# Two-layer network with LRU gating, attention and convolutional gated feed-forward

A Trainium2 kernel in Tile, and a series of changes to it. Each change is traced through the code, then its result is given.

The kernel runs two layers over 1280 token columns; matrix products use operands split into float32r halves `hi` and `lo`, and `gemm` issues three matmuls per pair. In `UpProj`, seven block products per output tile (`WHAT`) are summed by the closures from `part` into `p1` and the column ranges gA, gB, vA, vB of `fr`; `conv` then filters `fr` and stores one tile to `ysp`. ScalarE forms the `hi` halves, VectorE and GpSimd the `lo` halves and sums, TensorE the products in eight PSUM banks, and the SP queue issues the loads and stores. SBUF tensors sit at hand-computed offsets and are reused in rings such as `units` and `wslot`. Semaphores are generated from the recorded reads and writes, so the order in which the code issues them decides who waits for whom.

## The inputs

The reference program's inputs, by name, type and shape:

~~~text
x: float32 [1, 1024, 1024]
c: float32 [1, 1024]
ctx: float32 [1, 256, 1024]
c_ctx: float32 [1024]
w_mod: float32 [2, 1024, 6144]
b_mod: float32 [2, 6144]
norm1_g: float32 [2, 1024]
w_in: float32 [2, 1024, 2048]
lru_conv_w: float32 [2, 4, 512]
lru_conv_b: float32 [2, 512]
lru_w_a: float32 [2, 2, 8, 64, 64]
lru_b_a: float32 [2, 2, 512]
lru_w_x: float32 [2, 2, 8, 64, 64]
lru_b_x: float32 [2, 2, 512]
lru_lam: float32 [2, 2, 512]
ga_q_norm_g: float32 [2, 64]
ga_k_norm_g: float32 [2, 64]
wa_sink: float32 [2, 4]
w_out: float32 [2, 1024, 1024]
norm2_g: float32 [2, 1024]
w_up: float32 [2, 1024, 5632]
ffn_conv_w: float32 [2, 3, 5632]
ffn_conv_b: float32 [2, 5632]
w_down: float32 [2, 2816, 1024]
final_norm_g: float32 [1024]
~~~

## The kernel

This version passes the check below. Parts that the changes do not touch are left out, as marked.

~~~python
import math
from contextlib import ExitStack
import numpy as np
import concourse.bass as bass
import concourse.tile as tile
from concourse import mybir
F32 = mybir.dt.float32
F32R = mybir.dt.float32r
BF16 = mybir.dt.bfloat16
AF = mybir.ActivationFunctionType
OP = mybir.AluOpType
AX = mybir.AxisListType
P = 128
D = 1024
KT = D // P
SEQ = 1024
CTX = 256
TOK = SEQ + CTX
DEPTH = 2
HD = 64
DFF = 2816
NH = DFF // P
EPS = 1e-6
CHUNKS = {"c": (0, CTX), "A": (CTX, 512), "B": (CTX + 512, 512), "B0": (CTX + 512, 256), "B1": (CTX + 768, 256)}
PAD = 1288
PC, PL = 2, 260
NROW = 116
O_N1, O_N2, O_CW, O_CB, O_BA, O_BX, O_LAM, O_BM, O_FG = 0, 8, 16, 32, 36, 44, 52, 60, 108
SB0 = 16640
SB_END = 229368
class Region:
    def __init__(self, b, base, size):
        self.b, self.base, self.size, self.at = b, base, size, 0
    def take(self, name, shape, dtype=F32):
        t = self.b.sb(name, shape, dtype, self.base + self.at)
        n = int(np.prod(shape[1:])) * (2 if dtype == BF16 else 4)
        self.at += (n + 31) // 32 * 32
        assert self.at <= self.size, (name, self.at, self.size)
        return t
class UpProj:
    RING = (0, 1, 2, 3, 4, 5, 6)
    def __init__(self, b, l, chunks):
        self.b, self.l = b, l
        self.cs = "c" in chunks
        S = lambda i: b.A0 + 16384 * i
        two = lambda i: [(S(i) + 4096 * k, S(i) + 4096 * k + 2048) for k in range(4)]
        at = {"11": two(0), "21": two(1), "t3": two(2), "t2": two(3), "22": two(7),
              "t1": [(S(6) + 2048 * k, S(5) + 2048 * k) for k in range(4)],
              "t4": [(S(6) + 8192 + 2048 * k, S(5) + 8192 + 2048 * k) for k in range(4)]}
        self.x = {n: [tuple(b.sb("x" + n, [P, 512], F32R, o) for o in os) for os in v] for n, v in at.items()}
        self.f = {n: [b.sb("x" + n, [P, 512], F32, os[1]) for os in v] for n, v in at.items()}
        self.xc = [b.xtile(k, "c") for k in range(KT)]
        self.units = [b.W0 + 4096 * (i - 4) for i in range(10)]
        if not self.cs:
            self.units += [S(4) + 4096 * i for i in range(4)]
        self.u = 4
        self.w = {}
        self.late = []
        self.wup = b.io["w_up"][l].rearrange("(k p) n -> p k n", p=P)
        b.ps_i.pop(self.RING, None)
        o = S(8)
        self.fr = [b.sb("fr", [P, PAD], F32, o + 5152 * j) for j in range(2)]
        self.cv = [b.sb("cv", [P, PAD], F32, o + 5152 * (2 + j)) for j in range(2)]
        self.p1 = [b.sb("p1", [P, 512], F32, o + 5152 * 4 + 2048 * j) for j in range(2)]
    def norm(self, ch):
        b, nc, l = self.b, self.b.nc, self.l
        ahead = self.ahead() if ch == "B" else iter(())
        for k in range(KT):
            b.stats_add(ch, k)
        next(ahead, None)
        y = b.stats_fin(ch)
        next(ahead, None)
        if ch == "c":
            return b.norm_apply(l, 1, ch, self.xc, y)
        c0, n = CHUNKS[ch]
        bc = b.rstd_rows(ch, y)
        for _ in ahead:
            pass
        sh = lambda k: b.mod[l][:, 3, 0, k:k + 1]
        def scaled(t, k):
            b.stt(t, b.h[k][:, c0:c0 + n], b.gs[l][:, 1, 0, k:k + 1], bc, OP.mult, OP.mult)
        def both(name, k, t, s):
            hi, lo = self.x[name][k]
            b.act(hi, t, AF.Identity, bias=s)
            b.stt(lo, t, s, hi.bitcast(F32), OP.add, OP.subtract)
        f = self.f
        if ch == "A":
            for k in range(KT):
                t = f["t1"][k] if k < 4 else f["t4"][k - 4]
                scaled(t, k)
                both("11" if k < 4 else "21", k % 4, t, sh(k))
            return
        d = b.mt[2][:, 16:20]
        nc.vector.tensor_tensor(d, b.mod[l][:, 3, 0, 4:8], b.mod[l][:, 3, 0, 0:4], op=OP.subtract)
        for k in range(4):
            t1, t2, t3, t4, x2 = (f[q][k] for q in ("t1", "t2", "t3", "t4", "22"))
            scaled(t3, k)
            nc.vector.tensor_tensor(t1, t3, t1, op=OP.subtract)
            scaled(x2, k + 4)
            b.stt(t2, x2, sh(k + 4), t1, OP.add, OP.subtract)
            b.stt(t3, x2, d[:, k:k + 1], t3, OP.add, OP.subtract)
            b.stt(t4, t4, sh(k + 4), t2, OP.add, OP.subtract)
            both("22", k, x2, sh(k + 4))
            for t in ("t2", "t3", "t4", "t1"):
                hi, lo = self.x[t][k]
                b.split(hi, lo, f[t][k], pool_lo=t in ("t1", "t4"))
    def unit(self):
        o = self.units[self.u % len(self.units)]
        self.u += 1
        return o
    def load(self, j, z, k0, k1, o):
        t = z * NH + j
        raw = self.b.sb("wr", [P, k1 - k0, P], F32, o)
        self.b.nc.sync.dma_start(raw, self.wup[:, k0:k1, t * P:(t + 1) * P])
        return raw
    def pair(self, k, o, oh):
        return [self.b.sb("w", [P, k, P], F32R, q) for q in (oh, o)]
    def plain(self, j, z):
        k0 = 0 if z == 0 or self.cs else 4
        o = self.unit()
        oh = self.unit() if k0 == 0 else o + 2048
        raw = self.load(j, z, k0, 8, o)
        hi, lo = self.pair(8 - k0, o, oh)
        self.b.split(hi, lo, raw, pool_lo=True)
        for k in range(k0 // 4, 2):
            q = 4 * k - k0
            self.w[j, "gv"[z] + str(k + 1)] = hi[:, q:q + 4], lo[:, q:q + 4]
    def sums_g(self, j):
        o = self.unit()
        self.sg = self.load(j, 0, 0, 8, o), o, self.unit()
    def sums_v(self, j):
        b, nc = self.b, self.b.nc
        o = self.unit()
        v, oh = self.load(j, 1, 0, 8, o), self.unit()
        g, og, ogh = self.sg
        tt = lambda e, out, x, y, op: e.tensor_tensor(out, x, y, op=op)
        tt(nc.vector, v[:, 4:], v[:, :4], v[:, 4:], OP.add)
        tt(nc.gpsimd, v[:, :4], g[:, :4], v[:, :4], OP.subtract)
        tt(nc.vector, g[:, :4], v[:, 4:], g[:, :4], OP.subtract)
        tt(nc.gpsimd, g[:, 4:], g[:, 4:], g[:, :4], OP.subtract)
        for raw, r, h, names in ((g, og, ogh, ("s2", "s4")), (v, o, oh, ("s3", "s1"))):
            hi, lo = self.pair(8, r, h)
            b.split(hi, lo, raw, pool_lo=True)
            for q, n in enumerate(names):
                self.w[j, n] = hi[:, 4 * q:4 * q + 4], lo[:, 4 * q:4 * q + 4]
    def mm(self, j, w, x):
        ps = self.b.bank(self.RING)
        wh, wl = self.w[j, w]
        self.b.gemm(ps, [((wh[:, k], wl[:, k]), self.x[x][k]) for k in range(4)])
        return ps
    def context(self, j, z):
        if not self.cs:
            return lambda: None
        ps = self.b.bank(self.RING)[:, :256]
        self.b.gemm(ps, [((wh[:, k], wl[:, k]), self.xc[4 * q + k])
                         for q in range(2) for wh, wl in (self.w[j, "gv"[z] + str(q + 1)],) for k in range(4)])
        return lambda: self.b.act(self.fr[z][:, PC:PC + 256], ps)
    WHAT = {1: ("g1", "11"), 2: ("g2", "21"), 6: ("s2", "t2"), 3: ("s4", "22"), 7: ("s3", "t3"), 4: ("v2", "t4"),
            5: ("s1", "t1")}
    def part(self, j, n):
        b, nc = self.b, self.b.nc
        w, x = self.WHAT[n]
        ps = b.bank(self.RING)
        wh, wl = self.w[j, w]
        b.gemm(ps, [((wh[:, k], wl[:, k]), self.x[x][k]) for k in range(4)])
        gA, gB = (self.fr[0][:, PL + 512 * i:PL + 512 * i + 512] for i in range(2))
        vA, vB = (self.fr[1][:, PL + 512 * i:PL + 512 * i + 512] for i in range(2))
        u = self.p1[j % 2]
        def take():
            add = lambda out, y: nc.vector.tensor_tensor(out, ps, y, op=OP.add)
            if n == 1:
                b.act(u, ps)
            elif n == 5:
                add(gB, gB)
                add(vB, vB)
            else:
                add(*{2: (gA, u), 6: (u, u), 3: (gB, u), 7: (vB, u), 4: (vA, vB)}[n])
        return take
    def ahead(self):
        for j, n in ((0, 1), (1, 1), (0, 2), (1, 2)):
            self.late.append(self.context(0, n - 1) if self.cs and j else self.part(j, n))
            yield
    def early(self):
        self.plain(0, 0)
        self.plain(0, 1)
        if not self.cs:
            self.plain(1, 0)
    def conv(self, j, z):
        b, fc = self.b, self.b.fcol[self.l]
        a0, a1 = (PC if self.cs else PL), PL + SEQ
        t = z * NH + j
        c, r = self.cv[z], self.fr[z]
        b.act(c[:, a0:a1], r[:, a0:a1], AF.Identity, scale=fc[:, 1, t:t + 1], bias=fc[:, 3, t:t + 1])
        b.stt(c[:, a0:a1], r[:, a0 - 1:a1 - 1], fc[:, 0, t:t + 1], c[:, a0:a1], OP.mult, OP.add)
        b.stt(c[:, a0:a1], r[:, a0 + 1:a1 + 1], fc[:, 2, t:t + 1], c[:, a0:a1], OP.mult, OP.add)
        if z == 0:
            return b.act(c[:, a0:a1], c[:, a0:a1], AF.Silu)
        g = self.cv[0]
        b.nc.vector.tensor_mul(g[:, a0:a1], g[:, a0:a1], c[:, a0:a1])
        b.nc.sync.dma_start(b.ysp[j][:, a0 - PC:a1 - PC], g[:, a0:a1])
    def run(self, fillers):
        b = self.b
        for r in self.fr:
            for p, q in ((0, 2), (258, 260), (1284, 1286)):
                b.nc.gpsimd.memset(r[:, p:q], 0.0)
        def fill(n):
            for _ in range(n):
                next(fillers, None)
        n = 4 if self.cs else 3
        for take in self.late[:n]:
            take()
        for j in range(NH):
            if j == 1:
                for take in self.late[n:]:
                    take()
            if j > (0 if self.cs else 1):
                self.part(j, 1)()
                self.context(j, 0)()
                self.part(j, 2)()
            if j:
                self.plain(j, 1)
            if (self.cs or j) and j < NH - 1:
                self.plain(j + 1, 0)
            if j == 0:
                self.sums_g(0)
                self.sums_v(0)
            if j < NH - 1:
                self.sums_g(j + 1)
            fill(2)
            self.part(j, 6)()
            self.part(j, 3)()
            if 0 < j < NH - 1:
                self.sums_v(j + 1)
            fill(2)
            self.part(j, 7)()
            self.part(j, 4)()
            if j == 0:
                self.sums_v(1)
            else:
                self.context(j, 1)()
            fill(2)
            self.part(j, 5)()
            fill(2)
            self.conv(j, 0)
            self.conv(j, 1)
class Builder:
    def __init__(self, tc, io):
        self.tc, self.nc, self.io = tc, tc.nc, io
        self.n = 0
        self.ps_i = {}
    def sb(self, name, shape, dtype, off):
        self.n += 1
        return self.nc.alloc_sbuf_tensor_at(f"{name}_{self.n}", list(shape), dtype, offset=off).ap()
    def bank(self, ring):
        i = self.ps_i.get(ring, 0)
        self.ps_i[ring] = i + 1
        return self.banks[ring[i % len(ring)]]
    def act(self, out, in_, func=AF.Copy, **kw):
        return self.nc.scalar.activation(out, in_, func, **kw)
    def mm(self, out, lhsT, rhs, start, stop):
        return self.nc.tensor.matmul(out, lhsT, rhs, start=start, stop=stop)
    def tr(self, out, in_, n=P):
        return self.nc.tensor.transpose(out, in_, self.ident[:n, :n])
    def stt(self, out, in0, scalar, in1, op0, op1, eng=None):
        return (eng or self.nc.vector).scalar_tensor_tensor(out, in0, scalar, in1, op0=op0, op1=op1)
    def split(self, hi, lo, src, pool_lo=False):
        self.act(hi, src)
        if pool_lo:
            self.nc.gpsimd.tensor_tensor(lo, src, hi.bitcast(F32), op=OP.subtract)
        else:
            self.nc.vector.tensor_sub(lo, src, hi.bitcast(F32))
    def gemm(self, out, terms):
        n = len(terms) * 3
        i = 0
        for (wh, wl), (xh, xl) in terms:
            for a, b in ((wh, xh), (wh, xl), (wl, xh)):
                self.mm(out, a, b, i == 0, i == n - 1)
                i += 1
    def layout(self):
        at = SB0
        def reg(size):
            nonlocal at
            r = Region(self, at, size)
            at += size
            return r
# ... lines 286 to 294 left out
    def wslot(self, off=None):
        if off is None:
            off = self.W0 + (self.w_i % 6) * 4096
            self.w_i += 1
        return self.sb("w", [P, 1024], F32R, off)
    def rawslot(self):
        t = self.sb("raw", [P, 1024], F32, self.R0 + (self.r_i % 2) * 4096)
        self.r_i += 1
        return t
    def weight(self, src, kk, n, offs=(None, None), pool_lo=True):
        raw = self.rawslot()
        self.nc.sync.dma_start(raw.rearrange("p (k n) -> p k n", k=kk), src)
        hi, lo = self.wslot(offs[0]), self.wslot(offs[1])
        self.split(hi, lo, raw, pool_lo=pool_lo)
        return hi.rearrange("p (k n) -> p k n", k=kk), lo.rearrange("p (k n) -> p k n", k=kk)
    def xtile(self, k, ch):
        if ch == "c":
            t = self.sb("ac", [P, 2, CTX], F32R, self.A0 + (32 + k) * 2048)
            return t[:, 0], t[:, 1]
        i = (0 if ch == "A" else 16) + 2 * k
        return tuple(self.sb("a", [P, 512], F32R, self.A0 + (i + j) * 2048) for j in range(2))
    def xlo(self, k, ch):
        if ch == "c":
            return self.A0 + (32 + k) * 2048 + 1024
        return self.A0 + ((0 if ch == "A" else 16) + 2 * k + 1) * 2048
    def new_x(self, chunks):
        return {ch: [self.xtile(k, ch) for k in range(KT)] for ch in chunks}
    def constants(self):
# ... lines 323 to 370 left out
    def htiles(self):
        return [self.sb("h", [P, TOK], F32, self.H0 + k * 5120) for k in range(KT)]
    def load_rope(self):
        self.rope = self.sb("rope", [P, 8, 2, HD], F32, self.rope_at)
        self.nc.sync.dma_start(self.rope.rearrange("p t a d -> p t (a d)"),
                               self.io["rope"].rearrange("(t p) d -> p t d", p=P))
    def params_early(self):
        nc, io = self.nc, self.io
        craw = self.sb("craw", [16, P], F32, self.X0 + 4096)
        nc.sync.dma_start(craw[0:8], io["c"][0].rearrange("(k p) -> k p", p=P))
        nc.sync.dma_start(craw[8:16], io["c_ctx"].rearrange("(k p) -> k p", p=P))
        ps = self.bank((6,))
        self.tr(ps[:, :16], craw, 16)
        nc.vector.memset(self.cond, 0.0)
        self.act(self.cond[:, :, 0:2], ps[:, :16].rearrange("p (c k) -> p k c", c=2), AF.Silu)
# ... lines 386 to 440 left out
    def mod_step(self, l, step, raw=None):
# ... lines 442 to 464 left out
        if j in (1, 4):
            w = 0 if j == 1 else 1
            g = self.pcol[l][:, (O_N1, O_N2)[w]:(O_N1, O_N2)[w] + 8]
            for c in range(2):
                self.stt(self.gs[l][:, w, c], self.mod[l][:, j, c], 1.0, g, OP.add, OP.mult)
    def mod_rows(self, l, js, width, bufs):
        nc = self.nc
        pc = self.pcol[l]
        todo, raws = [], {}
        for j in js:
            cs = range(2 if j < 2 or l < DEPTH - 1 else 1)
            w = width // len(cs)
            todo += [(j, cs, w, c0, k) for c0 in range(0, D, w) for k in range(KT)]
        def load(i):
            if i >= len(todo):
                return
            j, cs, w, c0, k = todo[i]
            raws[i] = self.sb("mraw", [P, w], F32, bufs[i % len(bufs)])
            nc.sync.dma_start(raws[i], self.io["w_mod"][l][k * P:(k + 1) * P, j * D + c0:j * D + c0 + w])
        for i in range(len(bufs)):
            load(i)
        for i, (j, cs, w, c0, k) in enumerate(todo):
            yield
            raw = raws.pop(i)
            if k == 0:
                acc = [self.sb("macc", [P, w], F32, self.rope_at + 4 * w * c) for c in cs]
            for c in cs:
                col = self.cond[:, k, c:c + 1]
                if k == 0:
                    nc.vector.tensor_scalar(acc[c], raw, col, None, op0=OP.mult)
                else:
                    self.stt(acc[c], raw, col, acc[c], OP.mult, OP.add)
            load(i + len(bufs))
            if k < KT - 1:
                continue
            yield
            yield
            ng = w // P
            ps = self.bank((7,))
            for c in cs:
                for g in range(4):
                    o = (g % ng) * P
                    nc.tensor.matmul(ps[32 * g:32 * g + 32, c * P:(c + 1) * P], self.ones32,
                                     acc[c][:, o:o + P], start=True, stop=True, tile_position=(0, 32 * g))
            s = self.sb("ms", [P, 256], F32, self.rope_at)[:, :P * len(cs)]
            nc.vector.tensor_copy(s, ps[:, :P * len(cs)])
            yield
            ps = self.bank((7,))
            n0 = c0 // P
            for c in cs:
                self.tr(ps[:, c * P:(c + 1) * P], s[:, c * P:(c + 1) * P])
            for c in cs:
                v = ps[:, c * P:(c + 1) * P].rearrange("p (g r) -> p r g", g=4)[:, 0, :ng]
                m = self.mod[l][:, j, c, n0:n0 + ng]
                nc.vector.tensor_tensor(m, v, pc[:, O_BM + 8 * j + n0:O_BM + 8 * j + n0 + ng], op=OP.add)
                if j in (1, 4):
                    q = (O_N1 if j == 1 else O_N2) + n0
                    self.stt(self.gs[l][:, j // 4, c, n0:n0 + ng], m, 1.0, pc[:, q:q + ng], OP.add, OP.mult)
    def mod_fill(self):
        for s in (*range(16, 32), *range(40, 48)):
            self.mod_step(0, s, self.sb("mraw", [P, 1024], F32, self.X0 + 35872) if s < 32 else None)
            yield
    def rstd_from(self, out, v, t):
        nc = self.nc
        self.act(out, v, AF.Sqrt)
        nc.vector.reciprocal(out, out)
        nc.vector.tensor_tensor(t, out, out, op=OP.mult)
        nc.vector.tensor_tensor(t, t, v, op=OP.mult)
        nc.vector.tensor_scalar(t, t, -0.5, 1.5, op0=OP.mult, op1=OP.add)
        nc.vector.tensor_tensor(out, out, t, op=OP.mult)
    def stats_add(self, ch, k):
        nc = self.nc
        c0, n = CHUNKS[ch]
        src = self.h[k][:, c0:c0 + n]
        if k < 2:
            acc = self.sb("acc", [P, n], F32, self.T0 + 2048 * k)
            self.act(acc, src, AF.Square)
            self.acc = [acc] if k == 0 else self.acc + [acc]
        else:
            sq = self.sb("sq", [P, n], F32, self.T0 + 2048 * (2 + k % self.TN))
            self.act(sq, src, AF.Square)
            if k in (3, 5):
                nc.gpsimd.tensor_tensor(self.acc[1], self.acc[1], sq, op=OP.add)
            else:
                nc.vector.tensor_add(self.acc[0], self.acc[0], sq)
            if k == 6:
                nc.vector.tensor_add(self.acc[0], self.acc[0], self.acc[1])
    def stats_fin(self, ch):
        nc = self.nc
        n = CHUNKS[ch][1]
        nb = n // P
        ps = self.bank((6,))
        for b in range(nb):
            self.mm(ps[:, b:b + 1], self.acc[0][:, b * P:(b + 1) * P], self.ones, True, True)
        s = self.small[{"A": 0, "B": 1, "c": 2, "B0": 1, "B1": 2}[ch]]
        v, y, t = s[:, 0:nb], s[:, 8:8 + nb], s[:, 16:16 + nb]
        nc.vector.tensor_scalar(v, ps[:, :nb], 1.0 / D, EPS, op0=OP.mult, op1=OP.add)
        self.rstd_from(y, v, t)
        return y
    def rstd_rows(self, ch, y):
        n = CHUNKS[ch][1]
        bc = self.bank((4, 5))
        for b in range(n // P):
            self.tr(bc[:, b * P:(b + 1) * P], y[:, b:b + 1].to_broadcast([P, P]))
        return bc
    def norm_apply(self, l, w, ch, x, y):
        nc = self.nc
        c0, n = CHUNKS[ch]
        c = 1 if ch == "c" else 0
        bc = self.rstd_rows(ch, y)
        for k in range(KT):
            t = self.sb("nt", [P, n], F32, self.xlo(k, ch))
            sh = self.mod[l][:, 3 * w, c, k:k + 1]
            self.stt(t, self.h[k][:, c0:c0 + n], self.gs[l][:, w, c, k:k + 1], bc[:, :n], OP.mult, OP.mult)
            hi, lo = x[k]
            if k in (2, 5):
                self.act(t, t, AF.Identity, bias=sh)
                self.act(hi, t)
                nc.gpsimd.tensor_tensor(lo, t, hi.bitcast(F32), op=OP.subtract)
                continue
            self.act(hi, t, AF.Identity, bias=sh)
            self.stt(lo, t, sh, hi.bitcast(F32), OP.add, OP.subtract)
    def stats(self, ch):
        for k in range(KT):
            self.stats_add(ch, k)
        return self.stats_fin(ch)
    def norm(self, l, w, ch, x):
        self.norm_apply(l, w, ch, x, self.stats(ch))
# ... lines 593 to 602 left out
    def proj(self, l, i, ch, x, w, ring):
        n = CHUNKS[ch][1]
        ps = self.bank(ring)
        self.gemm(ps[:, :n], [((w[0][:, k], w[1][:, k]), x[ch][k]) for k in range(KT)])
        return i, ch, ps[:, :n]
# ... lines 608 to 616 left out
    def lslot(self, i, w=TOK):
        return self.sb("lru", [P, w], F32, self.X0 + i * 5120 + (32 if i else 0))
    def lru_raw(self, ct):
        if ct not in self.raws:
            r = self.raws[ct] = self.lslot(0, PAD)
            for a, b in ((0, 2), (258, 260), (1284, 1286)):
                self.nc.gpsimd.memset(r[:, a:b], 0.0)
        return self.raws[ct]
    def lru_gate(self, ct):
        if ct not in self.gates:
            self.gates[ct] = self.lslot(2)
        return self.gates[ct]
# ... lines 629 to 639 left out
    def lru(self, l, ct, u):
# ... lines 641 to 643 left out
        for d in range(2):
            j = 4 * d + ct
            A, B, C = (self.lslot(3 + (self.lru_i + q) % 4) for q in range(3))
# ... lines 647 to 669 left out
    def lru_out(self, l, ct):
        nc = self.nc
        c0 = 0 if l < DEPTH - 1 else CTX
        hs = self.hs
        y = self.sb("ya", [P, TOK], F32, self.H0 + ct * 5120)
        nc.vector.tensor_add(y[:, c0:], hs[0][:, c0:], hs[1][:, c0:])
        nc.vector.tensor_mul(y[:, c0:], y[:, c0:], self.gates[ct][:, c0:])
        self.ya[ct] = y
    def lru_weight(self, l, i, pool_lo=True):
        win = self.io["w_in"][l].rearrange("(k p) n -> p k n", p=P)
        c = (i % 2) * 512 + (i // 2) * P
        return self.weight(win[:, :, c:c + P], 8, P, pool_lo=pool_lo)
    def first_weights(self, l):
        return {i: self.lru_weight(l, i, i > 0) for i in range(3)}
    def in_proj(self, l, x, wc, fillers):
        nc, io = self.nc, self.io
        need = l < DEPTH - 1
        win = io["w_in"][l].rearrange("(k p) n -> p k n", p=P)
        self.raws, self.gates, self.ya, self.lru_i = {}, {}, {}, 0
        def save(ks):
            c0 = 0 if need else CTX
            for k in ks:
                nc.sync.dma_start(self.hsp[k][:, c0:], self.h[k][:, c0:])
        save((6, 7))
        self.load_bd(l)
        wp = {}
        def load(grp):
            ex = {1: (self.X0, self.X0 + 35872), 3: (self.X0 + 10240, self.X0 + 14336)}
            wp[grp] = [self.weight(win[:, 4 * q:4 * q + 4, 1024 + 256 * grp:1280 + 256 * grp], 4, 256,
                                   ex[grp] if q and grp in ex else (None, None), pool_lo=grp != 1)
                       for q in range(2)]
# ... lines 701 to 793 left out
    def global_qk(self, l):
        self.RT, self.RN = self.X0 + 30208, 2
        self.rms_heads(l)
        qs = [(self.gq[t // 5][:, t % 5:t % 5 + n], t, n) for t, n in ((2, 2), (4, 1), (5, 2), (7, 2), (9, 1))]
        self.apply_rope([(self.gk[:, 2:6], 2, 4), (self.gk[:, 6:10], 6, 4)], 2)
        self.apply_rope(qs, 4)
# ... lines 800 to 813 left out
    def kv_prep(self, g, K, V, idx):
# ... lines 815 to 817 left out
        KA, KB = (self.sb("K", [P, TOK], F32R, ko + 5120 * j) for j in range(2))
# ... lines 819 to 837 left out
    def tt2(self, dtype=F32R):
        self.t2_i += 1
        return self.sb("t2", [P, 512], dtype, self.TT + 2048 * (self.t2_i % 2))
    def prologue(self, l, kind, g, q, ctxq, unit):
        nc = self.nc
        KA = unit["kv"][0]
        win = kind == "w"
        i = self.u_i % 3
        self.u_i += 1
        qo = self.QQ + 4096 * i if i < 2 else self.H0 + 4 * 5120 if win else self.A0 + 28 * 2048
        QA, QB = (self.sb("Q", [P, 4, P], F32R, qo + 2048 * j) for j in range(2))
        Q = self.gq if kind == "g" else self.wq
        hl = self.tt2().rearrange("p (h b c d) -> p h b c d", h=2, b=2, c=2)
        for b in range(2):
            tt = b if ctxq else 2 + 2 * q + b
            src = Q[tt // 5][:, tt % 5, g * P:(g + 1) * P].rearrange("p (h d) -> p h d", h=2)
            self.act(hl[:, :, b, 0], src, AF.Copy, scale=0.125)
            self.stt(hl[:, :, b, 1], src, 0.125, hl[:, :, b, 0].bitcast(F32), OP.mult, OP.subtract)
        yield
        ps = self.bank((6, 7))
        for h in range(2):
            for b in range(2):
                self.tr(ps[:, (2 * h + b) * P:(2 * h + b + 1) * P],
                        hl[:, h, b].bitcast(F32).rearrange("p c d -> p (c d)"))
        fl = lambda z: z.rearrange("p a b -> p (a b)")
        self.act(fl(QA)[0:64], ps[0:64])
        nc.vector.tensor_copy(fl(QA)[64:128], ps[0:64])
        self.act(fl(QB)[0:64], ps[64:128])
        yield
        mt = self.mt[i]
        nkb = 1 if ctxq else 3 if not win else 2
        for h in range(2):
            for b in range(2):
                u = 2 * h + b
                if ctxq:
                    segs = [(0, CTX, [])]
                elif not win:
                    segs = [(CTX, 512, []), (CTX + 512, 512, []), (0, CTX, [])]
                else:
                    j = 2 * q + b
                    lo, hi = max(j - 1, 0), min(j + 1, 7)
                    mk = []
                    if j > 0:
                        mk.append((0, 3))
                    if j < 7:
                        mk.append(((hi - lo) * P, 0))
                    segs = [(CTX + lo * P, (hi - lo + 1) * P, mk), (0, CTX, [])]
                for s, (c0, n, mk) in enumerate(segs):
                    ps = self.bank((6, 7))
                    self.mm(ps[:, :n], QA[:, u], KA[:, c0:c0 + n], True, not mk)
                    for z, (o, w) in enumerate(mk):
                        self.mm(ps[:, o:o + P], self.identb, self.masks[:, w], False, z == len(mk) - 1)
                    nc.vector.reduce_max(mt[:, 4 * s + u:4 * s + u + 1], ps[:, :n], axis=AX.X)
                yield
        m = mt[:, 0:4]
        for s in range(1, nkb):
            nc.vector.tensor_tensor(m, m, mt[:, 4 * s:4 * s + 4], op=OP.max)
        if win:
            sk = self.sink[l][:, 2 * g:2 * g + 2].unsqueeze(2).to_broadcast([P, 2, 2])
            v = lambda z: z.rearrange("p (h b) -> p h b", h=2)
            nc.vector.tensor_tensor(v(m), v(m), sk, op=OP.max)
            e = mt[:, 12:16]
            nc.vector.tensor_tensor(v(e), sk, v(m), op=OP.subtract)
            self.act(e, e, AF.Exp)
            unit["e"] = e
        mr = self.mr[i]
        nc.vector.tensor_copy(mr[:, :, 0], m)
        nc.vector.tensor_tensor(mr[:, :, 1], m, mr[:, :, 0].bitcast(F32), op=OP.subtract)
        ps = self.bank((6, 7))
        self.tr(ps[0:8, :P], mr.bitcast(F32).rearrange("p u c -> p (u c)"))
        nc.vector.tensor_tensor(QB[64:72], ps[0:8, :P].unsqueeze(1).to_broadcast([8, 4, P]),
                                self.bm[0:8].unsqueeze(2).to_broadcast([8, 4, P]), op=OP.mult)
        unit["Q"] = (QA, QB)
        yield
    def main(self, l, kind, g, q, ctxq, unit, mix, tick):
        nc = self.nc
        KA, KB, Vt = unit["kv"]
        QA, QB = unit["Q"]
        win = kind == "w"
        fl = lambda z: z.rearrange("p a b -> p (a b)")
        kts = [(0, None), (1, None)]
        if not ctxq and not win:
            kts += [(2 + i, None) for i in range(8)]
        elif not ctxq:
            j = 2 * q
            kts += [(2 + j, 1), (3 + j, 2)]
            if j > 0:
                kts.append((1 + j, 0))
            if j + 2 < 8:
                kts.append((4 + j, 3))
        O = self.bank((4, 5))
        late = []
# ... lines 930 to 966 left out
    def finish(self, kind, g, q, ctxq, O, late, mix):
# ... lines 968 to 972 left out
        R = self.sb("R", [P, 256], F32, self.RY)
# ... lines 974 to 986 left out
    def attention_begin(self, l):
# ... lines 988 to 1009 left out
        while self.ready < 1:
            next(self.preps)
    def prep_all(self, l):
        for un in self.units:
            kind, g, q, c = un
            idx = 2 * (kind == "w") + g
            if len(self.kvs) <= idx:
                K, V = (self.gk, self.gv) if kind == "g" else (self.wk, self.wv)
                yield from self.kv_prep(g, K, V, idx)
            unit = {"kv": self.kvs[idx]}
            self.state.append(unit)
            yield from self.prologue(l, kind, g, q, c, unit)
            self.ready += 1
            yield
    def attention(self, l, mix):
        units = self.units
        self.RT, self.RN = self.A0 + 30 * 2048, 2
        side = iter(())
        steps = 9
        def tick(left):
            i = self.cur
            next(side, None)
            if self.ready >= min(i + 3, len(units)):
                return
            need = (i + 2 - self.ready) * steps - self.done
            if i + 2 < len(units) and units[i + 1][:2] != units[i][:2]:
                need += 4
            for _ in range(max(2, -(-need // (left + 1)))):
                if self.ready >= min(i + 3, len(units)):
                    return
                r = self.ready
                with self.tc.high_priority(200):
                    next(self.preps, None)
                self.done = 0 if self.ready > r else self.done + 1
        self.done = 0
        for i, un in enumerate(units):
            self.cur = i
            while self.ready <= i:
                next(self.preps)
                self.done = 0
            self.main(l, *un, self.state[i], mix, tick)
            if i < 4:
                self.mix_lru(l, i, mix)
            if i == 4:
                side = self.load_window(l)
            if i == len(units) // 2 - 3:
                for _ in side:
                    pass
        for _ in self.pend:
            pass
    def mix_lru(self, l, ct, mix):
        for ch in mix:
            c0, n = CHUNKS[ch]
            hi, lo = mix[ch][ct]
            self.split(hi, lo, self.ya[ct][:, c0:c0 + n])
    def load_window(self, l):
# ... lines 1066 to 1079 left out
        for t, n in ((2, 2), (4, 1), (5, 2), (7, 2), (9, 1)):
            self.apply_rope([(self.wq[t // 5][:, t % 5:t % 5 + n], t, n)], 4)
            yield
    def out_proj(self, l, mix, chunks):
        nc, io = self.nc, self.io
        wout = io["w_out"][l].rearrange("(k p) n -> p k n", p=P)
        c0 = 0 if "c" in chunks else CTX
        chunks = [ch for ch in ("c", "A", "B") if ch in chunks]
        self.h = self.htiles()
        for k in range(KT):
            nc.sync.dma_start(self.h[k][:, c0:], self.hsp[k][:, c0:])
        def one(n, ch, w):
            c0, m = CHUNKS[ch]
            ps = self.bank((0, 1, 2, 3))[:, :m]
            self.gemm(ps, [((w[0][:, k], w[1][:, k]), mix[ch][k]) for k in range(KT)])
            hv = self.h[n][:, c0:c0 + m]
            self.stt(hv, ps, self.mod[l][:, 2, 1 if ch == "c" else 0, n:n + 1], hv, OP.mult, OP.add)
        def spill(n):
            nc.sync.dma_start(self.hsp[n][:, c0:], self.h[n][:, c0:])
        rows = iter(())
        for n in range(5):
            w = self.weight(wout[:, :, n * P:(n + 1) * P], 8, P, pool_lo=n > 1)
            if n == 0 and l == 0:
                rows = self.mod_rows(l, (4,), 1024, [self.MS0] + [self.X0 + 2048 * q for q in range(3)])
            for ch in chunks:
                one(n, ch, w)
                next(rows, None)
                next(rows, None)
        for _ in rows:
            pass
        ws = [self.weight(wout[:, :, n * P:(n + 1) * P], 8, P,
                          tuple(self.X0 + 16384 + 4096 * (2 * (n - 5) + j) for j in range(2))) for n in range(5, 8)]
        for n in range(5):
            spill(n)
        up = UpProj(self, l, chunks)
        self.T0, self.TN = self.X0 + 40960, 2
        for ch in chunks:
            for n in range(5, 8):
                one(n, ch, ws[n - 5])
            if ch == "A":
                up.early()
            up.norm(ch)
        for n in range(5, 8):
            spill(n)
        self.T0, self.TN = self.X0 + 30944, 3
        return up
    def down_proj(self, l, chunks):
        nc, io = self.nc, self.io
        cs = "c" in chunks
        a0, a1 = (PC if cs else PL), PL + SEQ
        A, X = self.A0, self.X0
        wspots = (A + 49152, A + 57344, X + 20608, X + 28800, X + 36992, self.W0)
        ys, ws, accs = {}, {}, {}
        def fetch(j):
            o = X + 10304 * (j - 20) if j >= 20 else A + 10304 * (j % 4)
            yh, yl = (self.sb("y", [P, PAD], F32R, o + 5152 * q) for q in range(2))
            raw = self.sb("yr", [P, PAD], F32, o + 5152)
            nc.sync.dma_start(raw[:, a0:a1], self.ysp[j][:, a0 - PC:a1 - PC])
            o = A + 65536 + 8192 * (j - 20) if j >= 20 else wspots[j % 6]
            wh, wl = (self.sb("w", [P, D], F32R, o + 4096 * q) for q in range(2))
            wr = self.sb("wr", [P, D], F32, o + 4096)
            nc.sync.dma_start(wr, io["w_down"][l][j * P:(j + 1) * P, :])
            self.split(wh, wl, wr, pool_lo=True)
            self.split(yh[:, a0:a1], yl[:, a0:a1], raw[:, a0:a1])
            ys[j], ws[j] = (yh, yl), (wh, wl)
        def term(j, n, ch):
            c0, m = CHUNKS[ch]
            p0 = PC if ch == "c" else PL + c0 - CTX
            (wh, wl), (yh, yl) = ws[j], ys[j]
            return (wh[:, n * P:(n + 1) * P], wl[:, n * P:(n + 1) * P]), (yh[:, p0:p0 + m], yl[:, p0:p0 + m])
        def acc(n, ch):
            if ch == "c":
                o = X + 16384 + 1024 * n if n < 4 else A + 41216 + 1024 * (n - 4)
            else:
                o = (A + 65536 if ch == "A" else X) + 2048 * n
            if (n, ch) not in accs:
                accs[n, ch] = self.sb("da", [P, CHUNKS[ch][1]], F32, o)
            return accs[n, ch]
        def group(js, parts, ring, evac):
            for ch in parts:
                c0, m = CHUNKS[ch]
                g = self.mod[l][:, 5, 1 if ch == "c" else 0]
                for n in range(KT):
                    ps = self.bank(ring[ch] if isinstance(ring, dict) else ring)[:, :m]
                    self.gemm(ps, [term(j, n, ch) for j in js])
                    evac(n, ch, ps, g[:, n:n + 1], self.h[n][:, c0:c0 + m])
                yield ch
        def first(n, ch, ps, g, hv):
            self.act(acc(n, ch), ps, AF.Copy, scale=g)
        def add(n, ch, ps, g, hv):
            self.stt(hv, ps, g, hv, OP.mult, OP.add)
        order = ("A", "B", "c") if cs else ("A", "B")
        fetch(0)
        fetch(1)
        self.h = self.htiles()
        for q in range(0, NH - 2, 2):
            fetch(q + 2)
            fetch(q + 3)
            if q == 0:
                for ch in order:
                    c0, m = CHUNKS[ch]
                    for k in range(KT):
                        nc.sync.dma_start(self.h[k][:, c0:c0 + m], self.hsp[k][:, c0:c0 + m])
            for ch in group((q, q + 1), order, (0, 1, 2, 3, 4, 5, 6), first if q == 0 else add):
                if q:
                    continue
                c0, m = CHUNKS[ch]
                for n in range(KT):
                    hv = self.h[n][:, c0:c0 + m]
                    eng = nc.vector if ch == "A" else nc.gpsimd
                    eng.tensor_tensor(hv, hv, acc(n, ch), op=OP.add)
        def last(after):
            ring = {ch: (3, 7) if ch == "c" else (0, 1, 2, 3, 7) for ch in CHUNKS}
            for ch in group((NH - 2, NH - 1), order if cs else ("A", "B0", "B1"), ring, add):
                after(ch)
# ... lines 1195 to 1220 left out
    def build(self, ctx):
        tc, nc, io = self.tc, self.nc, self.io
        pp = ctx.enter_context(tc.tile_pool(name="ps", bufs=1, space=bass.MemoryType.PSUM))
        self.banks = [pp.tile([P, 512], F32, name=f"bank{i}", tag=f"bank{i}") for i in range(8)]
        self.hsp = nc.dram_tensor("h_spill", [KT, P, TOK], F32).ap()
        self.wsp = nc.dram_tensor("w_spill", [2, 10, P, 256], F32).ap()
        self.ysp = nc.dram_tensor("y_spill", [NH, P, PL + SEQ - PC], F32).ap()
# ... lines 1228 to 1240 left out
        for s in range(16):
            next(loads, None)
            next(loads, None)
            if s == 7:
                for _ in loads:
                    pass
            self.mod_step(0, s, self.sb("mraw", [P, 1024], F32, self.X0 + 8704 + 4096 * (s % 5)))
            if s == 8:
                y = self.stats_fin("A")
            if s == 7:
                self.lru_cols(0)
        first = self.first_weights(0)
        x = self.new_x(("A", "B", "c"))
        self.norm_apply(0, 0, "A", x["A"], y)
        self.load_x("B")
        self.norm(0, 0, "B", x["B"])
        self.load_x("c")
        self.norm(0, 0, "c", x["c"])
        self.load_rope()
        for l in range(DEPTH):
            need = l < DEPTH - 1
            chunks = ("A", "B", "c") if need else ("A", "B")
            if l:
                first = self.first_weights(l)
            self.in_proj(l, x, first, self.mod_fill() if l == 0 else iter(()))
            mix = self.new_x(chunks)
            self.attention(l, mix)
            up = self.out_proj(l, mix, chunks)
            fill = self.mod_rows(l + 1, range(6), 512, (self.MS0, self.rope_at + 2048)) if need else iter(())
            up.run(fill)
            for _ in fill:
                pass
            last = self.down_proj(l, chunks)
            if need:
                x = self.new_x(("A", "B", "c"))
                last(lambda ch: self.norm(l + 1, 0, ch, x[ch]))
                self.load_rope()
            else:
                last(lambda ch: self.final(ch))
def host_constants():
    cst = np.zeros((P, 644), np.float32)
# ... lines 1282 to 1296 left out
_INS = ["x", "c", "ctx", "c_ctx", "w_mod", "b_mod", "norm1_g", "w_in", "lru_conv_w", "lru_conv_b", "lru_w_a",
        "lru_b_a", "lru_w_x", "lru_b_x", "lru_lam", "ga_q_norm_g", "ga_k_norm_g", "wa_sink", "w_out", "norm2_g",
        "w_up", "ffn_conv_w", "ffn_conv_b", "w_down", "final_norm_g"]
def kernel(**inputs):
# ... lines 1301 to 1304 left out
    for name, a in [(n, inputs[n]) for n in _INS] + list(host_constants().items()):
        a = np.ascontiguousarray(a)
        arrays[f"in_{name}"] = a
        io[name] = nc.dram_tensor(f"in_{name}", a.shape, mybir.dt.from_np(a.dtype), kind="ExternalInput").ap()
    io["out"] = nc.dram_tensor("out_0", (1, SEQ, D), F32, kind="ExternalOutput").ap()
# ... lines 1310 to 1314 left out
~~~

## The check

Each version is built for the chip and then run in the instruction-level simulator with its race detector on. The run must end, and the outputs must be finite and agree with the reference within bounds. A version can fail by a data race (a PSUM bank conflict among them), a semaphore race, a deadlock, NaN or inf, wrong values, a read of memory that it has not written, or a refusal by the build. The simulator fills memory that was never written with NaN and refuses most reads of bytes that still belong to an earlier tile. Tile gives a tile its slot at its first write; tiles of one tag take their slots in the order in which the code first writes them, while other ready work may be reordered; a deadlock over slots is found when the kernel is built.

## Change 1, to the kernel above

~~~diff
--- before.py
+++ after.py
@@ -232,14 +232,14 @@
             if 0 < j < NH - 1:
                 self.sums_v(j + 1)
             fill(2)
-            self.part(j, 7)()
-            self.part(j, 4)()
+            self.part(j, 7)
+            self.part(j, 4)
             if j == 0:
                 self.sums_v(1)
             else:
-                self.context(j, 1)()
+                self.context(j, 1)
             fill(2)
-            self.part(j, 5)()
+            self.part(j, 5)
             fill(2)
             self.conv(j, 0)
             self.conv(j, 1)
~~~

Four calls in `UpProj.run` lose their trailing `()`, so the closures that `part(j, 7)`, `part(j, 4)`, `context(j, 1)` and `part(j, 5)` return are no longer run. Two things are to be checked: whether every column of `fr[0]` and `fr[1]` that `conv` reads holds the current `j`'s finished sums, and whether each `RING` bank is free when `gemm` writes it again.

In layer 0 `chunks` holds "c", so `self.cs` is true and all four closures of `late` run before the loop. Through `fr[1]`, the `memset` pads and `context(0, 1)` write columns 0 to 259 and 1284 to 1285. The 1024 columns between have three writers in `take`: `7: (vB, u)`, `4: (vA, vB)` and `add(vB, vB)` for n = 5. At j = 0 none of these closures runs.

`conv(0, 0)` finds all of `fr[0]` written, though gB lacks the sum of part 5. `conv(0, 1)` then starts with the activation on `r[:, a0:a1]`, columns 2 to 1283 of `fr[1]`. Of these, 1024 were never written through `fr[1]`, and the read fails.

The dropped closures were the only readers of their products, and each `gemm` opens with `i == 0` as its start flag. A later `gemm` on such a bank has no read of the dropped product to wait for, and the sums are simply lost. The short gB is a second fault, but it yields only a wrong number, while the read of `fr[1]` is refused.

Verdict: it reads memory that it has not written, or goes out of bounds.

Result: the version read memory that it had not written, or went out of bounds.

~~~text
RuntimeError: Attempt to read data for sbuf tensor fr_1052_6446 (id: 1057) accessed memory that's potentially conflicting with
  - h_906_5810 (line 253, 
~~~

## Change 2, to the kernel above

~~~diff
--- before.py
+++ after.py
@@ -38,7 +38,7 @@
         assert self.at <= self.size, (name, self.at, self.size)
         return t
 class UpProj:
-    RING = (0, 1, 2, 3, 4, 5, 6)
+    RING = (0, 1, 2, 3, 7, 6, 5, 4)
     def __init__(self, b, l, chunks):
         self.b, self.l = b, l
         self.cs = "c" in chunks
@@ -177,14 +177,18 @@
                 add(*{2: (gA, u), 6: (u, u), 3: (gB, u), 7: (vB, u), 4: (vA, vB)}[n])
         return take
     def ahead(self):
-        for j, n in ((0, 1), (1, 1), (0, 2), (1, 2)):
-            self.late.append(self.context(0, n - 1) if self.cs and j else self.part(j, n))
+        for j, n in ((0, 1), (0, 2), (1, 1), (1, 2))[:2 if self.cs else 4]:
+            self.late.append(self.part(j, n))
             yield
+        if self.cs:
+            self.late.append(self.context(0, 0))
     def early(self):
         self.plain(0, 0)
-        self.plain(0, 1)
         if not self.cs:
+            self.plain(0, 1)
             self.plain(1, 0)
+        self.sums_g(0)
+        self.sums_v(0)
     def conv(self, j, z):
         b, fc = self.b, self.b.fcol[self.l]
         a0, a1 = (PC if self.cs else PL), PL + SEQ
@@ -197,52 +201,40 @@
             return b.act(c[:, a0:a1], c[:, a0:a1], AF.Silu)
         g = self.cv[0]
         b.nc.vector.tensor_mul(g[:, a0:a1], g[:, a0:a1], c[:, a0:a1])
-        b.nc.sync.dma_start(b.ysp[j][:, a0 - PC:a1 - PC], g[:, a0:a1])
-    def run(self, fillers):
+        self.done = lambda: b.nc.sync.dma_start(b.ysp[j][:, a0 - PC:a1 - PC], g[:, a0:a1])
+    def run(self):
         b = self.b
         for r in self.fr:
             for p, q in ((0, 2), (258, 260), (1284, 1286)):
                 b.nc.gpsimd.memset(r[:, p:q], 0.0)
-        def fill(n):
-            for _ in range(n):
-                next(fillers, None)
-        n = 4 if self.cs else 3
-        for take in self.late[:n]:
+        for take in self.late[:3]:
             take()
+        self.done = lambda: None
         for j in range(NH):
-            if j == 1:
-                for take in self.late[n:]:
-                    take()
             if j > (0 if self.cs else 1):
                 self.part(j, 1)()
                 self.context(j, 0)()
                 self.part(j, 2)()
-            if j:
+            elif j:
+                self.late[3]()
+            if self.cs or j:
                 self.plain(j, 1)
-            if (self.cs or j) and j < NH - 1:
-                self.plain(j + 1, 0)
-            if j == 0:
-                self.sums_g(0)
-                self.sums_v(0)
+                if j < NH - 1:
+                    self.plain(j + 1, 0)
             if j < NH - 1:
                 self.sums_g(j + 1)
-            fill(2)
             self.part(j, 6)()
             self.part(j, 3)()
-            if 0 < j < NH - 1:
+            self.done()
+            if j < NH - 1:
                 self.sums_v(j + 1)
-            fill(2)
             self.part(j, 7)()
             self.part(j, 4)()
-            if j == 0:
-                self.sums_v(1)
-            else:
-                self.context(j, 1)()
-            fill(2)
+            self.context(j, 1)()
             self.part(j, 5)()
-            fill(2)
             self.conv(j, 0)
             self.conv(j, 1)
+        self.done()
 class Builder:
     def __init__(self, tc, io):
         self.tc, self.nc, self.io = tc, tc.nc, io
@@ -483,6 +475,8 @@
             nc.sync.dma_start(raws[i], self.io["w_mod"][l][k * P:(k + 1) * P, j * D + c0:j * D + c0 + w])
         for i in range(len(bufs)):
             load(i)
+        lag = 2 if len(bufs) > 4 else 0
+        rest = (3, 3) if lag else (2, 1)
         for i, (j, cs, w, c0, k) in enumerate(todo):
             yield
             raw = raws.pop(i)
@@ -494,11 +488,12 @@
                     nc.vector.tensor_scalar(acc[c], raw, col, None, op0=OP.mult)
                 else:
                     self.stt(acc[c], raw, col, acc[c], OP.mult, OP.add)
-            load(i + len(bufs))
+            if i >= lag:
+                load(i + len(bufs) - lag)
             if k < KT - 1:
                 continue
-            yield
-            yield
+            for _ in range(rest[0]):
+                yield
             ng = w // P
             ps = self.bank((7,))
             for c in cs:
@@ -508,7 +503,8 @@
                                      acc[c][:, o:o + P], start=True, stop=True, tile_position=(0, 32 * g))
             s = self.sb("ms", [P, 256], F32, self.rope_at)[:, :P * len(cs)]
             nc.vector.tensor_copy(s, ps[:, :P * len(cs)])
-            yield
+            for _ in range(rest[1]):
+                yield
             ps = self.bank((7,))
             n0 = c0 // P
             for c in cs:
@@ -1123,7 +1119,7 @@
             spill(n)
         self.T0, self.TN = self.X0 + 30944, 3
         return up
-    def down_proj(self, l, chunks):
+    def down_proj(self, l, chunks, fillers):
         nc, io = self.nc, self.io
         cs = "c" in chunks
         a0, a1 = (PC if cs else PL), PL + SEQ
@@ -1163,6 +1159,7 @@
                     ps = self.bank(ring[ch] if isinstance(ring, dict) else ring)[:, :m]
                     self.gemm(ps, [term(j, n, ch) for j in js])
                     evac(n, ch, ps, g[:, n:n + 1], self.h[n][:, c0:c0 + m])
+                    next(fillers, None)
                 yield ch
         def first(n, ch, ps, g, hv):
             self.act(acc(n, ch), ps, AF.Copy, scale=g)
@@ -1260,17 +1257,17 @@
         for l in range(DEPTH):
             need = l < DEPTH - 1
             chunks = ("A", "B", "c") if need else ("A", "B")
-            if l:
-                first = self.first_weights(l)
             self.in_proj(l, x, first, self.mod_fill() if l == 0 else iter(()))
             mix = self.new_x(chunks)
             self.attention(l, mix)
             up = self.out_proj(l, mix, chunks)
-            fill = self.mod_rows(l + 1, range(6), 512, (self.MS0, self.rope_at + 2048)) if need else iter(())
-            up.run(fill)
-            for _ in fill:
+            up.run()
+            fill = self.mod_rows(l + 1, range(6), 512, [self.W0 + 8192 + 2048 * q for q in range(8)])
+            last = self.down_proj(l, chunks, fill if need else iter(()))
+            for _ in fill if need else ():
                 pass
-            last = self.down_proj(l, chunks)
+            if need:
+                first = self.first_weights(l + 1)
             if need:
                 x = self.new_x(("A", "B", "c"))
                 last(lambda ch: self.norm(l + 1, 0, ch, x[ch]))
~~~

The `mod_rows` fillers move from `UpProj.run` to `down_proj` with eight buffers, `RING` gains bank 7, sums for `j = 0` load in `early`, and stores and `first_weights` move. Two things are to be checked: whether the `mraw` slots from `W0 + 8192` overlap no live bytes of `down_proj` or `first_weights`, and whether every closure in `late` is taken before its bank or target is reused.

Eight `mraw` slots of 2048 bytes span W0 + 8192 to W0 + 24576. Of the `wspots` only `self.W0` is given relative to W0, and a pair takes 2 × 4096 bytes, so that pair ends at W0 + 8192. `first_weights(l + 1)` fills all six `wslot` places, but it is issued after the drain of `fill`, and the weights for j = 20 and 21 sit at A + 65536. Step i loads index i + 6, that is slot (i − 2) mod 8, read two steps earlier. No live byte is overwritten.

In layer 0 `late` holds three closures in banks 0, 1 and 2, and `late[:3]` takes them all. In layer 1 it holds four; `part(1, 2)` stays in bank 3 while the five parts of j = 0 use banks 7, 6, 5, 4 and 0. `late[3]()` runs at j = 1, after `conv(0, 0)` has read gA and before the ring returns to bank 3.

The deferred `self.done()` is issued before the next `conv` rewrites `cv[0]`, so the store keeps its source.

Verdict: it passes the check.

Result: the version passed the check.

## Change 3, to the kernel above

~~~diff
--- before.py
+++ after.py
@@ -224,11 +224,20 @@
             if j == 0:
                 self.sums_g(0)
                 self.sums_v(0)
+            else:
+                if j > 1:
+                    self.part(j, 1)
+                self.plain(j, 1)
+                if j < NH - 1:
+                    self.plain(j + 1, 0)
+                if j > 1:
+                    self.context(j, 0)
+                    self.part(j, 2)
             if j < NH - 1:
                 self.sums_g(j + 1)
             fill(2)
-            self.part(j, 6)()
-            self.part(j, 3)()
+            self.part(j, 6)
+            self.part(j, 3)
             if 0 < j < NH - 1:
                 self.sums_v(j + 1)
             fill(2)
~~~

For `j > 0` the loop in `UpProj.run` issues `plain` and some `part` and `context` calls a second time, and `part(j, 6)` and `part(j, 3)` no longer run their closures. Two things are to be checked: whether `p1` and `gB` hold the sums that later parts add to, and whether the additional `unit()` calls leave every weight in place until its last matmul.

`late[0]` fills `p1[0]` from part 1 of j = 0. Part 6 adds into it, and part 3 is the first writer of gB, columns 772 to 1283 of `fr[0]`, by `3: (gB, u)`. At j = 0 `self.part(j, 6)` and `self.part(j, 3)` discard their closures. So `p1[0]` lacks one sum, which part 7 passes on into vB, and gB has no writer: the `memset` pads, the context and part 2 cover other columns. `self.part(j, 5)()` then runs `add(gB, gB)`, which reads 512 columns never written through `fr[0]`. The check fails there.

The ring of `units` has ten entries in layer 0, and `sums_g(1)` takes indices 14 and 15, entries 4 and 5. At j = 1 the regular `plain` calls take 18 to 21 and the repeated ones 22 to 25. The second `plain(2, 0)` thus writes entries 4 and 5 before `part(1, 6)` and `part(1, 3)` read "s2" and "s4" there. That is a second fault, but the loop reaches the read of gB one trip earlier, at j = 0.

Verdict: it reads memory that it has not written, or goes out of bounds.

Result: the version read memory that it had not written, or went out of bounds.

~~~text
RuntimeError: Attempt to read data for sbuf tensor fr_1051_6445 (id: 1056) accessed memory that's potentially conflicting with
  - h_905_5809 (line 262, 
~~~

## Change 4, to the kernel above

~~~diff
--- before.py
+++ after.py
@@ -206,13 +206,9 @@
         def fill(n):
             for _ in range(n):
                 next(fillers, None)
-        n = 4 if self.cs else 3
-        for take in self.late[:n]:
+        for take in self.late:
             take()
         for j in range(NH):
-            if j == 1:
-                for take in self.late[n:]:
-                    take()
             if j > (0 if self.cs else 1):
                 self.part(j, 1)()
                 self.context(j, 0)()
@@ -1129,7 +1125,7 @@
         a0, a1 = (PC if cs else PL), PL + SEQ
         A, X = self.A0, self.X0
         wspots = (A + 49152, A + 57344, X + 20608, X + 28800, X + 36992, self.W0)
-        ys, ws, accs = {}, {}, {}
+        ys, ws = {}, {}
         def fetch(j):
             o = X + 10304 * (j - 20) if j >= 20 else A + 10304 * (j % 4)
             yh, yl = (self.sb("y", [P, PAD], F32R, o + 5152 * q) for q in range(2))
@@ -1152,9 +1148,7 @@
                 o = X + 16384 + 1024 * n if n < 4 else A + 41216 + 1024 * (n - 4)
             else:
                 o = (A + 65536 if ch == "A" else X) + 2048 * n
-            if (n, ch) not in accs:
-                accs[n, ch] = self.sb("da", [P, CHUNKS[ch][1]], F32, o)
-            return accs[n, ch]
+            return self.sb("da", [P, CHUNKS[ch][1]], F32, o)
         def group(js, parts, ring, evac):
             for ch in parts:
                 c0, m = CHUNKS[ch]
~~~

`UpProj.run` takes every closure in `late` before the loop, and `acc` in `down_proj` allocates a fresh `da` tensor on each call rather than caching it in `accs`. Two things are to be checked: whether no closure in `late` overwrites columns of `fr` that `conv` for `j = 0` still needs, and whether the additions into `h` read bytes written through their own `da` tensor.

In layer 0 `late` has four entries and `n` was 4, so the takes are unchanged. In layer 1 `late` is parts (0, 1), (1, 1), (0, 2), (1, 2). The last two both write gA, columns 260 to 771 of `fr[0]`, and now both run before the loop. `conv(0, 0)` of layer 1 then reads the gate columns of j = 1, a fault of value.

In `down_proj` at q = 0, `first` calls `acc(n, "A")` for n = 0 to 7 and the activation writes eight `da` tensors at A + 65536 + 2048 n. After the `yield`, `eng.tensor_tensor(hv, hv, acc(n, ch), op=OP.add)` calls `acc` again. The ninth call returns a fresh `da` at the first one's offset, and nothing ever writes through it. The bytes still belong to the first `da`, and the read is refused.

Layer 0's `down_proj` precedes layer 1's `run`, so this read is met first. On a chip the offset holds the right bytes once the activation has finished, but the simulator's rule on ownership refuses the read all the same.

Verdict: it reads memory that it has not written, or goes out of bounds.

Result: the version read memory that it had not written, or went out of bounds.

~~~text
RuntimeError: Attempt to read data for sbuf tensor da_1565_11666 (id: 1570) accessed memory that's potentially conflicting with
  - da_1557_11632 (line 249, 
~~~

## Change 5, on top of change 2

~~~diff
--- before.py
+++ after.py
@@ -92,18 +92,27 @@
             return
         d = b.mt[2][:, 16:20]
         nc.vector.tensor_tensor(d, b.mod[l][:, 3, 0, 4:8], b.mod[l][:, 3, 0, 0:4], op=OP.subtract)
+        def halves(name, k):
+            b.split(*self.x[name][k], f[name][k])
         for k in range(4):
-            t1, t2, t3, t4, x2 = (f[q][k] for q in ("t1", "t2", "t3", "t4", "22"))
-            scaled(t3, k)
-            nc.vector.tensor_tensor(t1, t3, t1, op=OP.subtract)
-            scaled(x2, k + 4)
-            b.stt(t2, x2, sh(k + 4), t1, OP.add, OP.subtract)
-            b.stt(t3, x2, d[:, k:k + 1], t3, OP.add, OP.subtract)
-            b.stt(t4, t4, sh(k + 4), t2, OP.add, OP.subtract)
-            both("22", k, x2, sh(k + 4))
-            for t in ("t2", "t3", "t4", "t1"):
-                hi, lo = self.x[t][k]
-                b.split(hi, lo, f[t][k], pool_lo=t in ("t1", "t4"))
+            scaled(f["t3"][k], k)
+            nc.gpsimd.tensor_tensor(f["t1"][k], f["t3"][k], f["t1"][k], op=OP.subtract)
+            scaled(f["22"][k], k + 4)
+        for k in range(4):
+            b.stt(f["t2"][k], f["22"][k], sh(k + 4), f["t1"][k], OP.add, OP.subtract)
+            halves("t2", k)
+        for k in range(4):
+            b.stt(f["t3"][k], f["22"][k], d[:, k:k + 1], f["t3"][k], OP.add, OP.subtract)
+            both("22", k, f["22"][k], sh(k + 4))
+        for k in range(4):
+            halves("t3", k)
+        for k in range(4):
+            hi, lo = self.x["t2"][k]
+            b.stt(f["t4"][k], f["t4"][k], sh(k + 4), lo.bitcast(F32), OP.add, OP.subtract)
+            nc.vector.tensor_tensor(f["t4"][k], f["t4"][k], hi.bitcast(F32), op=OP.subtract)
+            halves("t4", k)
+        for k in range(4):
+            halves("t1", k)
     def unit(self):
         o = self.units[self.u % len(self.units)]
         self.u += 1
~~~

The chunk B part of `UpProj.norm` is split into several loops over `k`, moves one subtraction to GpSimd, and forms `t4` from the split halves of `t2`. Two things are to be checked: whether every `f` tile is read for the last time before the `lo` at its address is written, and whether `hi` plus `lo` of `x["t2"]` stands for `t2` closely enough in `t4`.

Each `f[n][k]` is allocated at `os[1]`, the address of that tile's `lo`. `f["t1"]` is read for the last time, apart from its own split, by the `b.stt` that forms `t2` in the second loop; its `lo` is written in the sixth. `f["22"]` feeds `t2` in the second loop and `t3` in the third, directly before `both("22", ...)` replaces it. `f["t3"]` feeds `t1` in the first loop and itself in the third, and is split in the fourth. `f["t2"]` is read only by its own `halves`. Every last use is issued before the overwrite, and the moved subtraction has only SBUF operands, which GpSimd can reach.

`halves("t2", k)` stores `hi` as `t2` in float32r and `lo` as the difference `t2` − `hi`. The fifth loop subtracts `lo` and then `hi` from `f["t4"]` plus the shift, reading both through the tensors that wrote them. `gemm` uses just this pair as its `t2` operand, so `t4` is formed from the value the products see, and that value differs from `t2` by no more than the rounding of `lo`.

Verdict: it passes the check.

Result: the version passed the check.

## Change 6, on top of change 5

~~~diff
--- before.py
+++ after.py
@@ -497,12 +497,11 @@
                     nc.vector.tensor_scalar(acc[c], raw, col, None, op0=OP.mult)
                 else:
                     self.stt(acc[c], raw, col, acc[c], OP.mult, OP.add)
-            if i >= lag:
-                load(i + len(bufs) - lag)
+            load(i + len(bufs))
             if k < KT - 1:
                 continue
-            for _ in range(rest[0]):
-                yield
+            yield
+            yield
             ng = w // P
             ps = self.bank((7,))
             for c in cs:
~~~

`mod_rows` reloads a buffer directly after its use, without `lag`, and yields twice rather than `rest[0]` times before the matmuls. Two things are to be checked: whether each `mraw` slot has been read by all its accumulations before the next `load` writes it, and whether `macc` at `rope_at` is complete and undisturbed when the `ones32` matmuls read it with fewer yields.

`down_proj` receives a generator with eight buffers, and index i lies in slot i mod 8. Step i issues one operation on VectorE per entry of `cs`, each reading `raw`, and only then `load(i + len(bufs))`, which writes the same slot. The reads are recorded first, so the DMA waits for them. Indices 0 to 7 are loaded at the start and i + 8 at step i, so each is loaded once. The call in `out_proj` has four buffers, where `lag` is 0 and `rest[0]` is 2; its behaviour is unchanged.

For the fillers of `down_proj`, `macc` is two tiles of 1024 bytes or one of 2048 from `rope_at`. All eight accumulations are issued before the matmuls with `self.ones32`, whose reads depend on the last of them. A `yield` returns to `group` and the loop around it, whose printed writes go to `self.h`, `da`, the fetched tiles and banks 0 to 6. `load_rope` comes after `last`, and the generator starts its next `macc` only after the copy to `ms` and the transposes. One yield fewer alters the spacing alone, and the sums read are complete.

Verdict: it passes the check.

Result: the version passed the check.

## Change 7, on top of change 5

~~~diff
--- before.py
+++ after.py
@@ -1168,7 +1168,6 @@
                     ps = self.bank(ring[ch] if isinstance(ring, dict) else ring)[:, :m]
                     self.gemm(ps, [term(j, n, ch) for j in js])
                     evac(n, ch, ps, g[:, n:n + 1], self.h[n][:, c0:c0 + m])
-                    next(fillers, None)
                 yield ch
         def first(n, ch, ps, g, hv):
             self.act(acc(n, ch), ps, AF.Copy, scale=g)
~~~

The call `next(fillers, None)` is removed from `group` in `down_proj`, so the `mod_rows` generator runs only in the loop of `build` that drains `fill`. Two things are to be checked: whether `mod[l + 1]` and `gs[l + 1]` are complete before anything reads them, and whether the `W0` buffers, `rope_at` and bank 7 are free for `mod_rows` at that later point.

`mod_rows(l + 1, range(6), ...)` has 128 steps: 2 × 4 × 8 for j < 2, with width 256, and 4 × 2 × 8 for the rest, with width 512. All of them are now issued by `for _ in fill if need else ():`. Until then the only part of `mod` that `down_proj` reads is `self.mod[l][:, 5, ...]`. Outside `mod_rows`, the first reader of `mod[l + 1]` and `gs[l + 1]` is `self.norm(l + 1, 0, ch, x[ch])` inside `last(...)`, issued after that loop. The values are complete and the reads depend on them.

The `W0` buffers begin at W0 + 8192. Of this area `down_proj` uses only W0 to W0 + 8192, for j = 5, 11 and 17, and the weights of `UpProj` in the upper part had their last matmuls issued in `up.run()`. `first_weights(l + 1)`, which takes the whole area, follows the drain.

The loop over q uses the ring `(0, 1, 2, 3, 4, 5, 6)`; bank 7 enters only with the rings of `last`, after the drain. `rope_at` receives the rope again from `self.load_rope()`, after `last`. All three are free for the 128 steps.

Verdict: it passes the check.

Result: the version passed the check.

## Change 8, to the kernel above

~~~diff
--- before.py
+++ after.py
@@ -38,7 +38,7 @@
         assert self.at <= self.size, (name, self.at, self.size)
         return t
 class UpProj:
-    RING = (0, 1, 2, 3, 4, 5, 6)
+    RING = (0, 1, 2, 3, 7, 6, 5, 4)
     def __init__(self, b, l, chunks):
         self.b, self.l = b, l
         self.cs = "c" in chunks
@@ -92,18 +92,27 @@
             return
         d = b.mt[2][:, 16:20]
         nc.vector.tensor_tensor(d, b.mod[l][:, 3, 0, 4:8], b.mod[l][:, 3, 0, 0:4], op=OP.subtract)
+        def halves(name, k):
+            b.split(*self.x[name][k], f[name][k])
         for k in range(4):
-            t1, t2, t3, t4, x2 = (f[q][k] for q in ("t1", "t2", "t3", "t4", "22"))
-            scaled(t3, k)
-            nc.vector.tensor_tensor(t1, t3, t1, op=OP.subtract)
-            scaled(x2, k + 4)
-            b.stt(t2, x2, sh(k + 4), t1, OP.add, OP.subtract)
-            b.stt(t3, x2, d[:, k:k + 1], t3, OP.add, OP.subtract)
-            b.stt(t4, t4, sh(k + 4), t2, OP.add, OP.subtract)
-            both("22", k, x2, sh(k + 4))
-            for t in ("t2", "t3", "t4", "t1"):
-                hi, lo = self.x[t][k]
-                b.split(hi, lo, f[t][k], pool_lo=t in ("t1", "t4"))
+            scaled(f["t3"][k], k)
+            nc.gpsimd.tensor_tensor(f["t1"][k], f["t3"][k], f["t1"][k], op=OP.subtract)
+            scaled(f["22"][k], k + 4)
+        for k in range(4):
+            b.stt(f["t2"][k], f["22"][k], sh(k + 4), f["t1"][k], OP.add, OP.subtract)
+            halves("t2", k)
+        for k in range(4):
+            b.stt(f["t3"][k], f["22"][k], d[:, k:k + 1], f["t3"][k], OP.add, OP.subtract)
+            both("22", k, f["22"][k], sh(k + 4))
+        for k in range(4):
+            halves("t3", k)
+        for k in range(4):
+            hi, lo = self.x["t2"][k]
+            b.stt(f["t4"][k], f["t4"][k], sh(k + 4), lo.bitcast(F32), OP.add, OP.subtract)
+            nc.vector.tensor_tensor(f["t4"][k], f["t4"][k], hi.bitcast(F32), op=OP.subtract)
+            halves("t4", k)
+        for k in range(4):
+            halves("t1", k)
     def unit(self):
         o = self.units[self.u % len(self.units)]
         self.u += 1
~~~

`RING` becomes all eight banks in a new order, and the chunk B part of `UpProj.norm` is split into several loops, with `t4` formed from the halves of `t2`. Two things are to be checked: whether bank 7 is never live for `UpProj` and the `mod_rows` fillers at once, and whether every `f` tile is last read before the `lo` at its address is written.

The first four indices of `RING` are banks 0 to 3, and they go to the four closures of `ahead`; none of those holds bank 7. In the loop every `part` and `context` call ends in `()`, so a bank 7 product and all its reads are issued before the next `fill`. `mod_rows` has no `yield` between its `ones32` matmuls and `tensor_copy(s, ...)`, nor between its transposes and the additions into `m`. Each use of bank 7 is issued whole before the next begins, and the accesses recorded for that one tile order a new matmul after the earlier reads. `out_proj` drains `rows` before it builds `UpProj`, and layer 1 has no fillers.

Each `f[n][k]` lies at the address of its `lo`. `f["t1"]` is last used by the second loop and split in the sixth; `f["22"]` feeds `t2` and `t3` before `both` replaces it; `f["t3"]` is rewritten in the third loop and split in the fourth. `t4` takes `t2` from the tensors `hi` and `lo`, so no `f` tile is read after its overwrite.

Verdict: it passes the check.

Result: the version passed the check.
